# A change to a kernel

A Trainium2 kernel in raw Bass. Each change is traced through the code before it is run; then its result is given, and at the end why.

## The inputs

From the reference program:

~~~python
D_MODEL = 1024
BATCH = 1
SEQ = 512
DEPTH = 2
CTX_LEN = 256
GRID_W = 64
POOL_WINDOWS = (2, 4, 8, 16)
POOL_GROUPS = len(POOL_WINDOWS)
POOL_GROUP_DIM = D_MODEL // 8
POOL_DIM = POOL_GROUPS * POOL_GROUP_DIM
MLA_HEADS = 8
QK_NOPE = 64
QK_ROPE = 32
V_DIM = 64
Q_LORA = D_MODEL // 4
KV_LORA = D_MODEL // 8
QK_DIM = QK_NOPE + QK_ROPE
KV_OFF = POOL_DIM + Q_LORA
MIX_IN = POOL_DIM + Q_LORA + KV_LORA + QK_ROPE
MIX_OUT = POOL_DIM + MLA_HEADS * V_DIM
ROPE_THETA = 10000.0
Q_BLOCK = 128
CONV_WIDTH = 31
N_EXPERTS = 16
EXPERT_FF = D_MODEL
CAPACITY_FACTOR = 2
EPS = 1e-6
N_EVEN = (DEPTH + 1) // 2
N_ODD = DEPTH // 2
kernel_name = "hybrid_pool_mla_conformer_ecmoe_dit"
_drawn_inputs = setup_inputs
def setup_inputs(seed: int = 0) -> dict:
    key = jax.random.key(seed)
    ks = jax.random.split(key, 32)
    nrm = lambda k, shape, s: jax.random.normal(k, shape, jnp.float32) * s
    D, L = D_MODEL, DEPTH
    return {
        "x": nrm(ks[0], (BATCH, SEQ, D), 1.0),
        "c": nrm(ks[1], (BATCH, D), 1.0),
        "ctx": nrm(ks[2], (BATCH, CTX_LEN, D), 1.0),
        "c_ctx": nrm(ks[3], (D,), 1.0),
        "ada_w": nrm(ks[4], (L, D, 6 * D), 0.5 * D ** -0.5),
        "ada_b": nrm(ks[5], (L, 6 * D), 0.02),
        "norm1_g": 1.0 + nrm(ks[6], (L, D), 0.02),
        "norm2_g": 1.0 + nrm(ks[7], (L, D), 0.02),
        "mix_w_in": nrm(ks[8], (N_EVEN, D, MIX_IN), D ** -0.5),
        "pool_w": nrm(ks[9], (N_EVEN, POOL_GROUPS, POOL_GROUP_DIM, POOL_GROUP_DIM), POOL_GROUP_DIM ** -0.5),
        "pool_scale": 1.0 + nrm(ks[10], (N_EVEN, POOL_DIM), 0.1),
        "q_norm_g": 1.0 + nrm(ks[11], (N_EVEN, Q_LORA), 0.02),
        "kv_norm_g": 1.0 + nrm(ks[12], (N_EVEN, KV_LORA), 0.02),
        "w_uq": nrm(ks[13], (N_EVEN, Q_LORA, MLA_HEADS * QK_DIM), Q_LORA ** -0.5),
        "w_ukv": nrm(ks[14], (N_EVEN, KV_LORA, MLA_HEADS * (QK_NOPE + V_DIM)), KV_LORA ** -0.5),
        "mix_w_out": nrm(ks[15], (N_EVEN, MIX_OUT, D), MIX_OUT ** -0.5),
        "conv_w_pw1": nrm(ks[16], (N_ODD, D, 2 * D), D ** -0.5),
        "conv_b_pw1": nrm(ks[17], (N_ODD, 2 * D), 0.02),
        "conv_w_dw": nrm(ks[18], (N_ODD, CONV_WIDTH, D), CONV_WIDTH ** -0.5),
        "conv_b_dw": nrm(ks[19], (N_ODD, D), 0.02),
        "conv_ln_g": 1.0 + nrm(ks[20], (N_ODD, D), 0.02),
        "conv_ln_b": nrm(ks[21], (N_ODD, D), 0.02),
        "conv_w_pw2": nrm(ks[22], (N_ODD, D, D), D ** -0.5),
        "conv_b_pw2": nrm(ks[23], (N_ODD, D), 0.02),
        "router_w": nrm(ks[24], (L, D, N_EXPERTS), D ** -0.5),
        "exp_wg": nrm(ks[25], (L, N_EXPERTS, D, EXPERT_FF), D ** -0.5),
        "exp_wu": nrm(ks[26], (L, N_EXPERTS, D, EXPERT_FF), D ** -0.5),
        "exp_wd": nrm(ks[27], (L, N_EXPERTS, EXPERT_FF, D), EXPERT_FF ** -0.5),
        "final_g": 1.0 + nrm(ks[28], (D,), 0.02),
    }
def setup_inputs(seed=0):
    import zlib
    import numpy as np
    out = dict(_drawn_inputs(seed))
    spreads = {}
    factors = {'ctx': 6.266,
     'c_ctx': 2.984,
     'norm1_g': 8.0,
     'norm2_g': 6.322,
     'q_norm_g': 8.0,
     'kv_norm_g': 8.0,
     'conv_b_pw1': 28.027,
     'conv_b_dw': 26.583,
     'conv_ln_g': 37.239,
     'conv_ln_b': 53.746,
     'conv_b_pw2': 28.82,
     'final_g': 7.479}
    for name, (base, spread) in spreads.items():
        noise = np.random.default_rng([zlib.crc32(name.encode()), seed]).standard_normal(out[name].shape)
        drawn = base * np.exp(spread * noise) if base else spread * noise
        out[name] = __import__('jax').numpy.asarray(drawn.astype(out[name].dtype))
    for name, factor in factors.items():
        out[name] = (out[name] * factor).astype(out[name].dtype)
    return out
~~~

## The kernel

This version passes the check below. Parts that the changes do not touch are left out, as marked.

~~~python
import concourse.bass as bass
import numpy as np
from concourse import mybir
from contextlib import ExitStack
D = 1024
N = 512
NCTX = 256
T = N // 128
CT = NCTX // 128
KT = T + CT
K8 = D // 128
HEADS = 8
# ... lines 13 to 26 left out
HALO = CONVW // 2
# ... lines 28 to 36 left out
WINDOWS = ((0, 98), (98, 98), (196, 98), (294, 75), (369, 98), (467, 45))
# ... lines 38 to 40 left out
def window_tiles(w):
    first, size = WINDOWS[w]
# ... lines 43 to 54 left out
WINDOW_PARTS = [(w, t) for w in range(len(WINDOWS)) for t in window_tiles(w)]
# ... lines 56 to 58 left out
def conv_tables():
# ... lines 60 to 62 left out
    def rows(at):
        turn = angle * ((at[:, None] * wave) % 128)
        return np.cos(turn), np.sin(turn)
    tab = np.zeros((128, TAB_WORDS))
    for i, (w, t) in enumerate(WINDOW_PARTS):
        first, size = WINDOWS[w]
        at = t * 128 + np.arange(128) - (first - HALO)
        c, s = rows(at)
        inside = (at >= 0) & (at < size + 2 * HALO)
        tab[:, i * 128:(i + 1) * 128] = np.where(is_sin, s, c) * inside[:, None]
    c, s = rows(np.arange(WIN_ROWS))
    weight = np.where((wave == 0) | (wave == 64), 1.0, 2.0)[:, None] / 128
    tab[:, TAB_INV:TAB_INV + WIN_ROWS] = weight * c.T
    tab[:, TAB_INV + WIN_ROWS:TAB_SPEC] = weight * np.where(is_sin[:, None], s.T, -s.T)
    c, s = rows(np.arange(CONVW))
    tab[0:CONVW, TAB_SPEC:TAB_SPEC + 128] = np.where(is_sin, s, c)
    tab[0:CONVW, TAB_SPEC + 128:TAB_WORDS] = np.where(is_sin, c, s)
    return tab.astype(np.float32)
def conditioning(s):
    return [("ada", (2 * s,), "S"), ("ada", (2 * s + 1,), "S"), ("sel", (s, 0), "V"), ("sel", (s, 1), "V")]
def l0_items():
    o = [("xT", (k,), "VS"[k % 2]) for k in range(K8)]
    o += [("cT", (k,), "VS"[k % 2]) for k in range(K8 // 2)]
    o += conditioning(0) + conditioning(1)
    o += [("zlat", (4,), "V"), ("zlat", (5,), "V"), ("params", (), "V"), ("zpool", (3,), "S"), ("zlat", (0,), "V"),
          ("latT", (4,), "S"), ("zpool", (2,), "S"), ("latT", (5,), "S"), ("zlat", (1,), "V"), ("latT", (0,), "S"),
          ("zpool", (1,), "S"), ("zlat", (2,), "V"), ("latT", (1,), "S"), ("zpool", (0,), "S"), ("zlat", (3,), "V"),
          ("latT", (2,), "S"), ("poolw", (3,), "S"), ("poolw", (2,), "S"), ("poolw", (1,), "S"), ("latT", (3,), "S"),
          ("poolw", (0,), "S")]
    o += [("value", (k,), "VS"[k % 2]) for k in range(KT)]
# ... lines 93 to 115 stand in the diff
    def pair(kind, i):
        return [(kind, (i, 0), "V"), (kind, (i, 1), "V")]
    def turn(t):
        return [("h1T", (t, 0), "V"), ("h1T", (t, 1), "S")]
    def swish(w):
        return [("lnT", (w, 0), "S"), ("lnT", (w, 1), "S")]
    def glu(t, n):
        return ("pwg", (t, n), "V"), ("pwa", (t, n), "V")
    spec = [("spec", (i, h), "S") for i in range(2) for h in range(2)]
    o = turn(0) + spec
    g, a = glu(0, 0)
    o += [g] + turn(1) + [a] + turn(2)
    g, a = glu(0, 1)
    o += [g, a] + turn(3)
    for t in (1, 2):
        g, a = glu(t, 0)
        o += [g] + pair("fwd", t - 1) + [a] + pair("inv", t - 1)
        g, a = glu(t, 1)
        o += [g, a] + swish(t - 1)
    g, a = glu(3, 0)
# ... lines 136 to 150 stand in the diff
def drains(engine, through):
    return sum(e == engine for _, _, e in ITEMS[:through + 1])
SPARE = ((SLOTS, SLOTS + 1, SLOTS + 2), (15, 16, 17))
SPARE_WORK = 3
SPARED = SPARE[0] + SPARE[1] + (SPARE_WORK,)
FIRST_LOADS = (0, 1, 6, 3, 2, 4, 7, 5, 9, 8)
ORDER = ([("ada", b) for b in range(4)] + [("mixin", 0), ("mixin", 1), ("band", 0)]
         + [("ada", b) for b in range(4, 2 * EARLY)] + [("late", 0), ("late", 1), ("mixout", 0), ("mixout", 1)]
         + [("ada", b) for b in range(2 * SECTIONS - 4, 2 * SECTIONS - 2)]
         + [("moe0", n) for n in range(12 * PAIRS) if n not in SPARED]
         + [("pw1", q) for q in range(4)] + [("pw2", 0), ("pw2", 1)]
         + [("ada", b) for b in range(2 * SECTIONS - 2, 2 * SECTIONS)]
         + [("moe1", n) for n in range(12 * PAIRS) if n not in SPARED])
GRANULE = {name: g for g, name in enumerate(ORDER)}
G_MIXIN, G_BAND, G_MIXOUT, G_PW1, G_PW2 = (GRANULE[(name, 0)] for name in ("mixin", "band", "mixout", "pw1", "pw2"))
MOE_GRANULES = 12 * PAIRS
def by_quarters(j, q):
    return isinstance(j, int) and ((j == 0 and q < 2) or j == PAIRS - 1)
G_LATE = GRANULE[("late", 0)]
TWO_DMAS = set()
def arrivals(g):
    return 16 * sum(LATE if ORDER[n][0] == "late" else 1 + (n in TWO_DMAS) for n in range(g % SLOTS, g + 1, SLOTS))
def last_use(g):
    name, i = ORDER[g]
    if name == "ada":
        return place(int(i >= 2 * SECTIONS - 2), "ada", i)
    if name == "pw1":
        return place(1, ("pwg", "pwa")[i % 2], T - 1, i // 2)
    return {"mixin": place(0, "zlat", T - 1), "band": place(0, "poolw", 0), "mixout": place(0, "mix", T - 1, i),
            "pw2": place(1, "pw2", T - 1, i)}[name]
# ... lines 181 to 187 left out
def build(nc, x_in, c_in, ctx_in, cctx_in, ada_w, ada_b, norm1_g, norm2_g, mix_w_in, pool_w, pool_scale,
          q_norm_g, kv_norm_g, w_uq, w_ukv, mix_w_out, pw1, b_pw1, w_dw, b_dw, ln_g, ln_b, pw2, b_pw2,
# ... lines 190 to 195 left out
    with stack:
# ... lines 197 to 203 left out
        hT = sb("hT", [128, K8, N])
# ... lines 205 to 229 left out
        ada_rows = sb("ada_rows", [128, 2, N])
        ARENA = 11450
        arena = sb("arena", [128, ARENA])
        def carver(at):
            here = [at]
# ... lines 235 to 247 left out
        cut = carver(0)
# ... lines 249 to 273 left out
        catT = hT
        hT_flat = hT[:, :, :].rearrange("p a b -> p (a b)")
# ... lines 276 to 284 left out
        cut = carver(0)
# ... lines 286 to 292 left out
        spare = [cut(SLOT_WORDS), hT[:, :, :].rearrange("p a b -> p (a b)")]
        spare_work = arena[:, silu_g.offset:silu_g.offset + SLOT_WORDS]
        assert token_iota.offset == silu_g.offset + SLOT_WORDS
        spare_parts = [xn_flat[:, 2 * D:4 * D], g1_row[:, :], ada_rows[:, :, :].rearrange("p a b -> p (a b)")]
        ROUTE = ARENA - 224
        assert spare[0].offset + SLOT_WORDS <= arena[:, ROUTE:].offset
        cut = carver(ROUTE)
# ... lines 300 to 304 left out
        cut = carver(0)
        affT = cut(N // 2)
# ... lines 307 to 315 left out
        cut = carver(0)
# ... lines 317 to 328 left out
        dw_rows = ada_rows[:, :, :].rearrange("p a b -> p (a b)")
# ... lines 330 to 336 left out
        PS = stack.enter_context(nc.psum_tensor("PS", [128, 8, N], fp32))
# ... lines 338 to 349 left out
        drained = {"V": drained_v, "S": drained_s}
        v_chain, p_chain = sem("v_chain"), sem("p_chain")
        ssq_ready, rstd_ready, xn_ready, x_updated = map(sem, ("ssq_ready", "rstd_ready", "xn_ready", "x_updated"))
# ... lines 353 to 375 left out
        NORM = {("n1", 0): 0, "ctx": 4, ("n2", 0): 6, ("n1", 1): 10, ("n2", 1): 14, "final": 18}
# ... lines 377 to 381 left out
        def _(sp):
# ... lines 383 to 401 left out
            def load_ada(b):
                g = GRANULE[("ada", b)]
# ... lines 404 to 415 left out
            at = 0
            for v in (ln_g[0, :], ln_b[0, :], pool_scale[0, :], q_norm_g[0, :], kv_norm_g[0, :]):
                n = v.shape[0] // 128
                sp.dma_start(vec_rows[at:at + n, :], v.rearrange("(c p) -> c p", p=128)).then_inc(params_in, 16)
                at += n
            assert at == VEC_ROWS
# ... lines 422 to 458 left out
            def spare_free(l, i):
                if i == 0 and l == 0:
                    sp.wait_ge(o_done, HEADS)
                elif i == 0:
                    sp.wait_ge(drained_v, drains("V", place(1, "inv", len(WINDOWS) - 1, 1)))
                elif i == 1:
                    sp.wait_ge(filled, place(l, "logit", T - 1) + 1)
                elif i == 3 and l == 0:
                    sp.wait_ge(o_done, HEADS)
                elif i == 3:
                    sp.wait_ge(filled, place(1, "lnT", len(WINDOWS) - 1, 1) + 1)
                else:
                    sp.wait_ge(xn_saved, 16 * T * (l + 1))
                    sp.wait_ge(x_updated, 8 * l + 8)
                    sp.wait_ge(drained_v, drains("V", place(l, "sel", SECTIONS - 2 + l, 1)))
# ... lines 474 to 533 left out
            for h in range(2):
                g = G_PW2 + h
                load(g, [(slot(g).rearrange("p (k n) -> p k n", k=K8),
                          pw2[0, :, h * N:(h + 1) * N].rearrange("(k p) n -> p k n", p=128))])
# ... lines 538 to 550 left out
        def _(pe):
# ... lines 552 to 565 left out
            def ada_turn(bank, half):
                rows = ada_rows[:, :, :].rearrange("p a b -> p (a b)")
# ... lines 568 to 570 left out
            def mix_part(n, k0, k1):
                t, half = ITEMS[n][1]
# ... lines 573 to 581 left out
            def fill(n):
                l = n >= IN_L1
                kind, args, _ = ITEMS[n]
                bank, before = bank_of(n)
                if before is not None:
                    e = ITEMS[before][2]
# ... lines 588 to 592 left out
                elif kind == "ada":
# ... lines 594 to 600 left out
                elif kind == "sel":
                    drained_through(n - 1, "S")
# ... lines 603 to 614 left out
                elif kind in ("zlat", "zpool"):
# ... lines 616 to 619 left out
                    for k in range(K8):
                        if k % 4 == 0:
                            wait_granule(G_MIXIN + k // 4)
                        if kind == "zpool":
                            w = slot(G_MIXIN + k // 4)[:, (k % 4) * MIX_IN + t * 128:(k % 4) * MIX_IN + (t + 1) * 128]
                            last = nc.tensor.matmul(B, w, hT[:, k, :], start=k == 0, stop=k == K8 - 1)
                            continue
                        w = slot(G_MIXIN + k // 4)[:, (k % 4) * MIX_IN + a:(k % 4) * MIX_IN + b]
                        h = hT[:, k, t * 128:(t + 1) * 128] if t < T else hcT[:, k, (t - T) * 128:(t - T + 1) * 128]
                        last = nc.tensor.matmul(B[:, 0:b - a], h, w, start=k == 0, stop=k == K8 - 1)
                elif kind == "latT":
                    t = args[0]
                    pe.wait_ge(drained_v, drains("V", place(0, "zlat", t)))
                    if t == LAT_ORDER[0]:
                        pe.wait_ge(drained_v, drains("V", place(0, "params")))
                    row = lat[:, LAT_ORDER.index(t) % 2, :]
                    if t < T:
                        for i in range(2):
                            transpose(B[:, i * 128:(i + 1) * 128], row[:, i * 128:(i + 1) * 128])
                    transpose(B[:, 256:384], row[:, QL:QL + KVL])
                    last = transpose(B[0:64, 384:512], row[:, QL + KVL:LROW])
                elif kind == "poolw":
                    g = args[0]
                    wait_granule(G_BAND)
                    pe.wait_ge(pooled, 4 - g)
                    w = slot(G_BAND)[:, 0:4 * 128].rearrange("p (g n) -> p g n", g=4)
                    last = nc.tensor.matmul(B, w[:, g, :], diffT[:, g, :], start=True, stop=True)
                elif kind == "value":
                    kt = args[0]
                    drained_through(place(0, "latT", 3), "S")
                    pe.wait_ge(attn_w_in, 16 * 4)
# ... lines 651 to 664 stand in the diff
                    for i in range(4):
                        last = transpose(B[:, i * 128:(i + 1) * 128], rows[:, t, 4 * half + i::K8])
                elif kind == "shift":
                    pe.wait_ge(shift_ready, 1 + l)
                    last = nc.tensor.matmul(B[:, 0:EXPERTS], ones[:, :], shift_sums[:, :], start=True, stop=True)
                elif kind == "logit":
                    t = args[0]
                    drained_through(place(l, "hT", t, 1))
                    for k in range(K8):
                        last = nc.tensor.matmul(B[:, 0:EXPERTS], hT[:, k, t * 128:(t + 1) * 128],
                                                router[:, int(l), k, :], start=k == 0, stop=k == K8 - 1)
                elif kind == "affT":
                    pe.wait_ge(aff_ready, T * l + 2 * args[0] + 2)
                    for i in range(2):
                        last = transpose(B[0:EXPERTS, i * 128:(i + 1) * 128], aff[:, 2 * args[0] + i, :])
                elif kind == "slotT":
                    pe.wait_ge(ranked, 1 + l)
                    keep_warm(2)
                    pe.wait_ge(slots_ready, 1 + l)
                    for i, row in enumerate((token_row, gates)):
                        for e in range(2):
                            last = nc.tensor.matmul(B[64 * e:64 * e + 64, i * PAIRS:(i + 1) * PAIRS], row[0:EXPERTS, :],
                                                    ident[0:EXPERTS, e:EXPERTS:2], start=True, stop=True)
                elif kind == "spec":
# ... lines 689 to 692 left out
                elif kind in ("pwg", "pwa"):
                    t, c = args
                    drained_through(place(1, "h1T", t, 1))
# ... lines 696 to 698 left out
                    for k in range(K8):
                        last = nc.tensor.matmul(B, hT[:, k, t * 128:(t + 1) * 128], w[:, k, :],
                                                start=k == 0, stop=k == K8 - 1)
                elif kind == "fwd":
                    w, h = args
                    tiles = window_tiles(w)
                    pe.wait_ge(drained_v, drains("V", place(1, "pwa", tiles[-1], h)))
# ... lines 706 to 709 left out
                elif kind == "inv":
                    w, h = args
                    size = WINDOWS[w][1]
                    pe.wait_ge(drained_v, drains("V", place(1, "fwd", w, h)))
# ... lines 714 to 716 left out
                elif kind == "lnT":
                    w, i = args
                    size = WINDOWS[w][1]
# ... lines 720 to 723 left out
                elif kind == "pw2":
                    t, half = args
                    wait_granule(G_PW2 + half)
                    ends = [w for w, (first, size) in enumerate(WINDOWS) if first < (t + 1) * 128]
                    pe.wait_ge(drained_s, drains("S", place(1, "lnT", ends[-1], 1)))
                    for k in range(K8):
                        w = slot(G_PW2 + half)[:, k * N:(k + 1) * N]
                        last = nc.tensor.matmul(B, hT[:, k, t * 128:(t + 1) * 128], w, start=k == 0, stop=k == K8 - 1)
                last.then_inc(filled, 1)
            pe.wait_ge(ones_set, 2)
            for n in range(len(L0)):
                fill(n)
            drained_through(len(L0) - 1)
            S = [PS[:, 2 * b:2 * b + 2, :].rearrange("p a b -> p (a b)") for b in range(2)]
# ... lines 738 to 748 left out
            def project_keys(j):
# ... lines 750 to 752 left out
                nc.tensor.matmul(S[0][:, 0:512], wk_stage, kvT[:, 0:512], start=True, stop=True)
                nc.tensor.matmul(S[0][:, 512:768], wk_stage, kvT[:, 512:768], start=True, stop=True)\
                  .then_inc(k_projected, 1)
            def score(h, odd, qt):
# ... lines 757 to 761 left out
                for a, b in ((0, 512), (512, 768)):
                    last = nc.tensor.matmul(S[qt % 2][:, a:b], qT[:, qt * 128:(qt + 1) * 128], keys[odd][:, a:b],
                                            start=True, stop=True)
                last.then_inc(scores_ready, 1)
            def turn(h, qt):
                pe.wait_ge(exp_scaled, 4 * h + qt + 1)
                if not (isinstance(h, int) and h == 0 and qt == 0):
                    pe.wait_ge(pT_drained, 4 * h + qt)
                for k in range(KT):
                    last = transpose(PT[:, k * 128:(k + 1) * 128], exps[:, qt % 2, k * 128:(k + 1) * 128])
                last.then_inc(pT_ready, 1)
# ... lines 773 to 798 left out
            def head(h, odd, first, more, late):
                if not first:
                    turn(h - 1, 2)
# ... lines 802 to 805 left out
                if not first:
                    turn(h - 1, 3)
# ... lines 808 to 812 left out
                turn(h, 0)
# ... lines 814 to 818 left out
                turn(h, 1)
# ... lines 820 to 834 left out
            mix_part(len(L0), 0, K8 // 2)
            turn(HEADS - 1, 2)
            mix_part(len(L0), K8 // 2, K8 - 1)
            turn(HEADS - 1, 3)
            mix_part(len(L0) + 1, 0, K8 - 1)
# ... lines 840 to 842 left out
            for n in range(len(L0), IN_L1):
# ... lines 844 to 911 left out
            def pair(l, j, odd):
                g = j + PAIRS * l
                first, last_pair = (isinstance(j, int) and j == i for i in (0, PAIRS - 1))
                pe.wait_ge(xs_drained_v, g + 1)
                pe.wait_ge(xs_drained_s, g + 1)
                half_products(l, j, 0, xsT, 0, None if first else g - 1)
                half_products(l, j, 4, xsT, 2, None if first else g - 1)
                if not last_pair:
                    pe.wait_ge(silu_done, 2 * g + 2)
                    turn_rows(l, j + 1, 1 - odd)
                if not first:
                    scatter_part(g - 1, 6)
                pe.wait_ge(act_done, 2 * g + 2)
                for k in range(K8):
                    last = transpose(PS[:, 2 + k // 4, (k % 4) * 128:(k % 4 + 1) * 128], act[:, k::K8])
                    if k % 4 == 3:
                        last.then_inc(aT_filled, 1)
                if not first:
                    scatter_part(g - 1, 7)
                pe.wait_ge(aT_drained_v, g + 1)
                pe.wait_ge(aT_drained_s, g + 1)
                half_products(l, j, 8, actT, 4)
                if not first:
                    pe.wait_ge(scat_added, g * 8)
                if last_pair:
                    scatter(g)
                    pe.wait_ge(scat_added, g * 8 + 8)
            def mixture(l):
                keep_warm(3)
                turn_rows(l, 0, 0)
                pair(l, 0, 0)
                pair(l, 1, 1)
                with pe.Fori(1, PAIRS // 2 - 1, 1) as i:
                    pair(l, 2 * i, 0)
                    pair(l, 2 * i + 1, 1)
                pair(l, PAIRS - 2, 0)
                pair(l, PAIRS - 1, 1)
            drained_through(IN_L1 - 1)
            mixture(0)
            for n in range(IN_L1, len(ITEMS)):
                fill(n)
            drained_through(len(ITEMS) - 1)
            mixture(1)
        @block.scalar
        def _(act_e):
# ... lines 957 to 959 left out
            def save_rows(l, t):
                act_e.wait_ge(xn_ready, NORM[("n2", l)] + t + 1)
# ... lines 962 to 964 left out
            def load_gate(l, s, saved):
                act_e.wait_ge(gates_saved, 16 * saved)
                row, arrived = ((g1_row, g1_in), (g2_row, g2_in))[s // 3]
                act_e.dma_start(row[:, :], gates_dram[l][s // 3].unsqueeze(0).to_broadcast([128, D])).then_inc(arrived, 16)
            def drain(n):
                l = int(n >= IN_L1)
                kind, args, engine = ITEMS[n]
                B = PS[:, bank_of(n)[0], :]
                if engine == "S":
                    act_e.wait_ge(filled, n + 1)
                    if drains("S", n - 1):
                        act_e.wait_ge(drained_s, drains("S", n - 1))
                if kind == "zlat":
                    t = args[0]
                    act_e.wait_ge(filled, n + 1)
                    if t != LAT_ORDER[0]:
                        act_e.wait_ge(lat_ssq_ready, LAT_ORDER.index(t))
                    off = 0
                    if t < T:
                        sc.activation(lat_junk[:, 0:QL], B[:, 0:QL], ACT.Square, accum_out=lat_ssq[:, t, 0:1])
                        off = QL
                    sc.activation(lat_junk2, B[:, off:off + KVL], ACT.Square, accum_out=lat_ssq[:, t, 1:2])\
                      .then_inc(lat_ssq_ready, 1)
# ... lines 988 to 994 stand in the diff
                if kind == "logit":
                    t = args[0]
                    act_e.wait_ge(drained_v, drains("V", n))
                    sc.activation(shifted[:, t, :], shifted[:, t, :], ACT.Exp, accum_out=aff_cols[:, 1, t:t + 1])\
                      .then_inc(aff_exp_done, 1)
                    save_rows(l, t)
                    return
                if kind == "pwg":
                    t, c = args
                    act_e.wait_ge(drained_v, drains("V", n))
                    sig = ada_rows[:, c, :]
                    sc.activation(sig, sig, ACT.Sigmoid).then_inc(sig_done, 1)
                    return
                if kind == "sel" and args in ((2, 1), (SECTIONS - 1, 1)):
                    act_e.wait_ge(drained_v, drains("V", n))
                    save_gate(*((0, 2) if args[0] == 2 else (1, 5)))
                    return
                if kind == "sel" and args == (1, 1):
                    act_e.wait_ge(drained_v, drains("V", n))
                    act_e.wait_ge(drained_s, drains("S", n))
                    for k in (2, 3, 6, 7):
                        last = sc.activation(hcT[:, k, :], hcT[:, k, :], ACT.Identity, bias=cols[:, 0, 0, 1, k:k + 1],
                                             scale=amp[:, 0, 0, 1, k:k + 1])
                    last.then_inc(modulated_s, 1)
                    for k in range(1, K8, 2):
                        last = sc.activation(hT[:, k, :], hT[:, k, :], ACT.Identity, bias=cols[:, 0, 0, 0, k:k + 1],
# ... lines 1021 to 1023 left out
                if engine != "S":
                    return
                if kind == "ada":
                    last = sc.activation(ada_rows[:, args[0] % 2, :], B, ACT.Copy)
                elif kind == "xT":
                    last = sc.activation(hT[:, args[0], :], B, ACT.Copy)
# ... lines 1030 to 1037 left out
                elif kind == "latT":
# ... lines 1039 to 1044 left out
                    at = (t - T if t >= T else CT + t) * 128
                    sc.activation(kvT[:, at:at + 128], B[:, 256:384], ACT.Copy, scale=kvg[:, 0:1])
                    last = sc.activation(kT[64:128, at:at + 128], B[0:64, 384:512], ACT.Copy)
# ... lines 1048 to 1051 left out
                elif kind in ("hT", "h1T"):
                    t, half = args
                    if kind == "hT":
                        last = sc.activation(hT[:, 4 * half:4 * half + 4, t * 128:(t + 1) * 128],
                                             B.rearrange("p (k n) -> p k n", k=4), ACT.Copy)
                    else:
                        act_e.wait_ge(cols_ready, 1)
                        for i in range(4):
                            k = 4 * half + i
                            last = sc.activation(hT[:, k, t * 128:(t + 1) * 128], B[:, i * 128:(i + 1) * 128],
                                                 ACT.Identity, bias=cols[:, 1, 0, 0, k:k + 1],
                                                 scale=amp[:, 1, 0, 0, k:k + 1])
                elif kind == "affT":
                    last = sc.activation(affT[0:EXPERTS, :], B[0:EXPERTS, 0:N // 2], ACT.Copy)
# ... lines 1066 to 1068 left out
                elif kind == "lnT":
                    w, i = args
                    first, size = WINDOWS[w]
                    for q in range(4):
                        k = 4 * i + q
                        last = sc.activation(hT[:, k, first:first + size], B[:, 128 * q:128 * q + size], ACT.Silu,
# ... lines 1075 to 1085 left out
            for t in range(CT):
                act_e.wait_ge(ctx_arrived[t], 16)
                square(NORM["ctx"] + t, ctx_x[:, t, :], (g1_row, g2_row)[t][:, :])
            for n in range(len(L0)):
                drain(n)
            S = [PS[:, 2 * b:2 * b + 2, :].rearrange("p a b -> p (a b)") for b in range(2)]
# ... lines 1092 to 1096 left out
            def two_keys(j):
# ... lines 1098 to 1100 left out
                for odd in range(2):
                    sc.activation(keys[odd][0:NOPE, :], S[0][64 * odd:64 * odd + NOPE, 0:768], ACT.Copy)\
# ... lines 1103 to 1109 left out
            def late_rows_out(h, b):
                act_e.wait_ge(late_filled, 2 * h + b + 1)
                sc.activation(ada_rows[:, b, :], PS[:, 7, :], ACT.Copy).then_inc(late_rows, 1)
            def head(j, odd, first, more, late):
                h = 2 * j + odd
                for qt in range(T):
# ... lines 1116 to 1120 left out
                    sc.activation(exps[:, qt % 2, :], S[qt % 2][:, 0:768], ACT.Exp, bias=biases[:, qt:qt + 1],
# ... lines 1122 to 1133 left out
            act_e.wait_ge(drained_s, drains("S", len(L0) - 1))
# ... lines 1135 to 1146 left out
            for n in range(len(L0), IN_L1):
                if n == place(0, "mix", 1, 1):
# ... lines 1149 to 1157 left out
            def pair(l, j, more):
                g = j + PAIRS * l
                act_e.wait_ge(moe_used, g * 12 + 4)
                for half in range(2):
                    sc.activation(silu_g[:, half, :], PS[:, half, :], ACT.Silu).then_inc(silu_done, 1)
                act_e.wait_ge(aT_filled, g * 2 + 2)
                sc.activation(actT[:, 4:8, :].rearrange("p a b -> p (a b)"), PS[:, 3, :], ACT.Copy)\
                  .then_inc(aT_drained_s, 1)
                if more:
                    gathered(l, g + 1)
            def mixture(l):
                gathered(l, PAIRS * l)
                with act_e.Fori(0, PAIRS - 1, 1) as j:
                    pair(l, j, True)
# ... lines 1172 to 1174 left out
                pair(l, PAIRS - 1, False)
            mixture(0)
            load_gate(1, 2, 3)
            for t in range(T):
                act_e.wait_ge(scat_added, 8 * PAIRS - 8 + 2 * t + 2)
                square(NORM[("n1", 1)] + t, x[:, t, :], xn[:, t, :])
            for n in range(IN_L1, len(ITEMS)):
                drain(n)
            load_gate(1, 5, 4)
            mixture(1)
            for t in range(T):
                act_e.wait_ge(scat_added, 16 * PAIRS - 8 + 2 * t + 2)
                square(NORM["final"] + t, x[:, t, :], xn[:, t, :])
        @block.vector
        def _(dve):
            v = nc.vector
            chain = Chain(dve, v_chain)
            def normalise(m, dst, src):
                dve.wait_ge(rstd_ready, m + 1)
                v.tensor_scalar(dst, src, rstd[:, m:m + 1], None, ALU.mult).then_inc(xn_ready, 1)
            def amplitude(l, norm, samples=1):
                for i in range(samples):
                    last = v.scalar_tensor_tensor(amp[:, l, norm, i, :], cols[:, l, 3 * norm + 1, i, :], 1.0,
                                                  ng[:, l, norm, :], ALU.add, ALU.mult)
                return last
            cols_flat = cols[:, :, :, :, :].rearrange("p a b v k -> p (a b v k)")
            bias_flat = ada_bias[:, :, :, :].rearrange("p a b k -> p (a b k)")
            def section_cols(n):
                return cols_flat[:, bass.ds(n * 2 * K8, 2 * K8)].rearrange("p (v k) -> p v k", v=2)
            def section_sum(n, half, B):
                parts = B.rearrange("p (k i v c) -> p v k i c", k=4, i=4, v=2)[:, :, :, :, 0]
                return v.tensor_reduce(section_cols(n)[:, :, 4 * half:4 * half + 4], parts, AX.X, ALU.add)
            def section_bias(n):
# ... lines 1208 to 1214 stand in the diff
                dve.wait_ge(drained_v, drains("V", place(l, "pw2" if l else "mix", t, half)))
                if l:
                    dve.wait_ge(bias_added, t + 1)
                v.tensor_tensor(x[:, t, half * N:(half + 1) * N], x[:, t, half * N:(half + 1) * N], tmp, ALU.add)\
                 .then_inc(x_updated, 1)
            def fold_router(l):
                r = router[:, l, :, :]
                chain(v.tensor_tensor(shift_parts[:, :, :], r, cols[:, l, 3, 0, :].unsqueeze(2).to_broadcast([128, K8, EXPERTS]),
                                      ALU.mult))
                v.tensor_tensor(r, r, amp[:, l, 1, 0, :].unsqueeze(2).to_broadcast([128, K8, EXPERTS]), ALU.mult)
                v.tensor_reduce(shift_sums[:, :], shift_parts[:, :, :].rearrange("p k e -> p e k"), AX.X, ALU.add)\
                 .then_inc(shift_ready, 1)
            def choose(l):
                dve.wait_ge(drained_s, drains("S", place(l, "affT", 0)))
                rounds = CAP // 8
                src = affT[0:LISTS, :]
                for r in range(rounds):
                    top = best[0:LISTS, 8 * r:8 * r + 8]
                    chain(v.max(top, src))
                    if r == rounds - 3:
                        v.tensor_copy(ranked_mark[:, :], minus_half[:, :]).then_inc(ranked, 1)
                    rest = left[r % 2][0:LISTS, :]
                    if r < rounds - 1:
                        v.match_replace(rest, top, src, -1.0).then_inc(v_chain, 1)
# ... lines 1239 to 1255 left out
            def window_means(g):
# ... lines 1257 to 1260 left out
                dve.wait_ge(drained_s, drains("S", place(0, "zpool", g)))
# ... lines 1262 to 1271 left out
                for at, first, n in ((EDGE_AT[g], 0, width // 2), (EDGE_AT[g] + width // 2, N - width // 2 + 1, width // 2 - 1)):
                    if n:
                        chain(v.tensor_tensor(sums[:, first:first + n], sums[:, first:first + n], edges[:, at:at + n],
                                              ALU.mult))
                v.scalar_tensor_tensor(diffT[:, g, :], sums, 1.0 / width, u[:, 8:8 + N], ALU.mult, ALU.subtract)                 .then_inc(pooled, 1)
            def drain(n):
                l = int(n >= IN_L1)
                kind, args, engine = ITEMS[n]
                B = PS[:, bank_of(n)[0], :]
                if engine != "V":
                    return
                dve.wait_ge(filled, n + 1)
                if n:
                    dve.wait_ge(drained_v, drains("V", n - 1))
                if kind == "params":
                    last = v.tensor_copy(vecT[:, :], B[:, 0:VEC_ROWS])
                elif kind == "sel":
# ... lines 1289 to 1300 left out
                    dve.wait_ge(drained_v, drains("V", n))
                    if s == 1:
                        for i, ks in ((1, (0, 1, 4, 5)), (0, range(0, K8, 2))):
                            for k in ks:
                                part = (hT, hcT)[i][:, k, :]
# ... lines 1306 to 1309 left out
                elif kind == "xT":
                    last = v.tensor_copy(hT[:, args[0], :], B)
# ... lines 1312 to 1314 left out
                elif kind == "zlat":
# ... lines 1316 to 1319 left out
                    if seq >= 2:
                        dve.wait_ge(filled, place(0, "latT", LAT_ORDER[seq - 2]) + 1)
# ... lines 1322 to 1345 left out
                elif kind in ("mix", "pw2"):
                    t, half = args
                    residual(l, t, half, B)
                    if half and t == 0:
                        normalise(NORM[("n2", l)], xn[:, 0, :], x[:, 0, :])
                    return
                elif kind == "hT":
                    t, half = args
                    last = v.tensor_copy(hT[:, 4 * half:4 * half + 4, t * 128:(t + 1) * 128],
                                         B.rearrange("p (k n) -> p k n", k=4))
                elif kind == "h1T":
                    t, half = args
                    for i in range(4):
                        k = 4 * half + i
                        last = v.tensor_scalar(hT[:, k, t * 128:(t + 1) * 128], B[:, i * 128:(i + 1) * 128],
                                               amp[:, 1, 0, 0, k:k + 1], cols[:, 1, 0, 0, k:k + 1],
                                               ALU.mult, ALU.add)
                elif kind == "affT":
                    v.tensor_copy(affT[32:LISTS, :], B[0:EXPERTS, 0:N // 2]).then_inc(drained_v, 1)
                    dve.wait_ge(drained_v, drains("V", n))
                    choose(l)
                    return
                elif kind == "shift":
                    last = v.tensor_copy(shift_row[:, :], B[:, 0:EXPERTS])
                elif kind == "logit":
                    t = args[0]
                    m = NORM[("n2", l)] + t
# ... lines 1373 to 1387 left out
                elif kind == "slotT":
# ... lines 1389 to 1392 left out
                elif kind == "pwg":
                    t, c = args
                    last = v.tensor_tensor(ada_rows[:, c, :], B, pw1_rows[:, 1, c * N:(c + 1) * N], ALU.add)
                elif kind == "pwa":
# ... lines 1397 to 1402 left out
                    last = v.tensor_tensor(u, u, ada_rows[:, c, :], ALU.mult)
                elif kind == "fwd":
                    w, h = args
                    if w:
                        dve.wait_ge(filled, place(1, "inv", w - 1, h) + 1)
                    else:
                        dve.wait_ge(drained_s, drains("S", place(1, "spec", 1, 1)))
# ... lines 1410 to 1412 left out
                elif kind == "inv":
                    w, h = args
                    size = WINDOWS[w][1]
                    if w >= 2:
                        dve.wait_ge(filled, place(1, "lnT", w - 2, 1) + 1)
# ... lines 1418 to 1423 left out
                    if h == 1:
                        dve.wait_ge(drained_v, drains("V", n))
# ... lines 1426 to 1437 left out
            for t in range(CT):
                normalise(NORM["ctx"] + t, ctx_x[:, t, :], ctx_x[:, t, :])
            for n in range(len(L0)):
                drain(n)
                if ITEMS[n][:2] in POOLED:
                    window_means(POOLED[ITEMS[n][:2]])
            S = [PS[:, 2 * b:2 * b + 2, :].rearrange("p a b -> p (a b)") for b in range(2)]
# ... lines 1445 to 1462 left out
            def head(h, first, more, late):
                for qt in range(T):
# ... lines 1465 to 1471 left out
                    v.reduce_max(maxima[:, qt:qt + 1], S[qt % 2][:, 0:768], AX.X).then_inc(max_step, 1)
# ... lines 1473 to 1500 left out
            for n in range(len(L0), IN_L1):
# ... lines 1502 to 1513 left out
            def scattered_last(l):
                for t in range(T):
# ... lines 1516 to 1519 left out
                    elif l == 0:
                        normalise(NORM[("n1", 1)] + t - 1, xn[:, t - 1, :], x[:, t - 1, :])
            def pair(l, j, first, more):
                g = j + PAIRS * l
                if not first:
                    scattered(g - 1, range(6))
                dve.wait_ge(moe_used, g * 12 + 8)
                for half in range(2):
                    dve.wait_ge(silu_done, g * 2 + half + 1)
                    v.tensor_tensor(act[:, half * N:(half + 1) * N], silu_g[:, half, :], PS[:, 2 + half, :], ALU.mult)\
                     .then_inc(act_done, 1)
                if not first:
                    scattered(g - 1, (6,))
                dve.wait_ge(aT_filled, g * 2 + 1)
                v.tensor_copy(actT[:, 0:4, :].rearrange("p a b -> p (a b)"), PS[:, 2, :]).then_inc(aT_drained_v, 1)
                if more:
                    gathered(l, g + 1)
                if not first:
                    scattered(g - 1, (7,))
                v.tensor_scalar(hot, token_iota, token_col[:, bass.ds(j, 1)], None, ALU.is_equal).then_inc(hot_built, 1)
                dve.wait_ge(moe_used, g * 12 + 12)
                for half in range(2):
                    v.scalar_tensor_tensor(y_rows[:, half * N:(half + 1) * N], PS[:, 4 + half, :],
                                           gate_col[:, bass.ds(j, 1)], g2_row[:, half * N:(half + 1) * N],
                                           ALU.mult, ALU.mult).then_inc(y_done, 1)
                if not more:
                    scattered_last(l)
            def mixture(l):
# ... lines 1548 to 1550 left out
                pair(l, 0, True, True)
                with dve.Fori(1, PAIRS - 1, 1) as j:
                    pair(l, j, False, True)
                pair(l, PAIRS - 1, False, False)
            dve.wait_ge(drained_v, drains("V", IN_L1 - 1))
            mixture(0)
            dve.wait_ge(cols_ready, 1)
            normalise(NORM[("n1", 1)] + T - 1, xn[:, T - 1, :], x[:, T - 1, :])
            for n in range(IN_L1, len(ITEMS)):
                drain(n)
            dve.wait_ge(drained_v, drains("V", len(ITEMS) - 1))
            mixture(1)
            dve.wait_ge(final_in, 16)
            for t in range(T):
                m = NORM["final"] + t
# ... lines 1566 to 1569 left out
        def _(pool):
            p = nc.gpsimd
            chain = Chain(pool, p_chain)
            def reciprocal_root(m):
                pool.wait_ge(ssq_ready, m + 1)
                chain(p.tensor_scalar(ms[:, m:m + 1], ssq[:, m:m + 1], 1.0 / D, EPS, ALU.mult, ALU.add))
                p.tensor_tensor(rstd[:, m:m + 1], ms[:, m:m + 1], minus_half[:, :], ALU.pow).then_inc(rstd_ready, 1)
            pool.wait_ge(ones_set, 2)
            for m in range(6):
                reciprocal_root(m)
            pool.wait_ge(filled, place(0, "cT", K8 // 2 - 1) + 1)
            for i in range(2):
                for at in (0, 8 + N):
                    p.memset(u_padded[:, i, at:at + 8], 0.0).then_inc(pads_set, 1)
# ... lines 1584 to 1606 left out
            def stage_two_heads(j):
# ... lines 1608 to 1612 left out
                if isinstance(j, int):
                    pool.wait_ge(drained_v, drains("V", len(L0) - 1))
                    pool.wait_ge(drained_s, drains("S", len(L0) - 1))
# ... lines 1616 to 1618 left out
            ukv_heads = ukv.rearrange("p (h e) -> p h e", h=HEADS)
            stage_two_heads(0)
            with pool.Fori(1, HEADS // 2, 1) as j:
                stage_two_heads(j)
            def gather_rows(l):
                p.iota(token_iota, [[1, N]], base=0, channel_multiplier=0, allow_small_or_imprecise_dtypes=True)\
                 .then_inc(iota_set, 1)
                pool.wait_ge(xn_saved, 16 * T * (l + 1))
                pool.wait_ge(drained_v, drains("V", place(l, "slotT")))
                for j in range(PAIRS):
                    if j >= 2:
                        pool.wait_ge(xs_filled, 2 * (PAIRS * l + j - 2) + 2)
                    p.indirect_dma_start(xs_rows[j % 2], None, xn_dram[l],
                                         bass.IndirectOffsetOnAxis(ap=token_at[:, j:j + 1], axis=0))\
                     .then_inc(rows_in[j % 2], 16)
            for t in range(T):
                reciprocal_root(NORM[("n2", 0)] + t)
            gather_rows(0)
            for t in range(T):
                reciprocal_root(NORM[("n1", 1)] + t)
            pool.wait_ge(bias_in, 16)
            pool.wait_ge(g1_in, 32)
            chain(p.tensor_tensor(bias_row, bias_row, g1_row[:, :], ALU.mult))
            pool.wait_ge(xn_ready, NORM[("n1", 1)] + T)
            for t in range(T):
                p.tensor_tensor(x[:, t, :], x[:, t, :], bias_row, ALU.add).then_inc(bias_added, 1)
            for w, (first, size) in enumerate(WINDOWS):
                if w == len(WINDOWS) - 1:
                    reciprocal_root(NORM[("n2", 1)])
                pool.wait_ge(ln_stats_done, w + 1)
                chain(p.tensor_scalar(ln_ms[0:size, :], ln_mv[0:size, 1:2], 1.0, EPS, ALU.mult, ALU.add))
                p.tensor_tensor(ln_rstd[0:size, :], ln_ms[0:size, :], minus_half[0:size, :], ALU.pow)\
                 .then_inc(ln_rstd_done, 1)
            for t in range(1, T):
                reciprocal_root(NORM[("n2", 1)] + t)
            gather_rows(1)
            for t in range(T):
                reciprocal_root(NORM["final"] + t)
_INS = ["x", "c", "ctx", "c_ctx", "ada_w", "ada_b", "norm1_g", "norm2_g", "mix_w_in", "pool_w", "pool_scale",
        "q_norm_g", "kv_norm_g", "w_uq", "w_ukv", "mix_w_out", "conv_w_pw1", "conv_b_pw1", "conv_w_dw", "conv_b_dw",
        "conv_ln_g", "conv_ln_b", "conv_w_pw2", "conv_b_pw2", "router_w", "exp_wg", "exp_wu", "exp_wd", "final_g"]
def tables():
    import numpy as np
    small = np.zeros((128, 194), np.float32)
    small[:, 0:128] = np.eye(128, dtype=np.float32)
    small[:, 128:192] = np.arange(64, dtype=np.float32)
    small[0::32, 192] = 1.0
    small[16::32, 193] = 1.0
    tok = np.arange(N)
    inv = (1.0 / (10000.0 ** (np.arange(0, 16, 2, dtype=np.float32) / 16))).astype(np.float32)
    pos = np.stack([tok // 64, tok % 64], 1).astype(np.float32)
    ang = (pos[:, :, None] * inv).astype(np.float32)
    cos = np.repeat(np.cos(ang)[:, :, None, :], 2, axis=2).reshape(N, ROPE).astype(np.float32)
    sin = (np.repeat(np.sin(ang)[:, :, None, :], 2, axis=2)
           * np.array([-1.0, 1.0])[None, None, :, None]).reshape(N, ROPE).astype(np.float32)
    rope = np.zeros((128, N + 2 * T * ROPE), np.float32)
    rope[64:96, 0:N] = cos.T
    rope[96:128, 0:N] = sin.T
    rope[:, N:N + T * ROPE] = cos.reshape(T, 128, ROPE).transpose(1, 0, 2).reshape(128, T * ROPE)
    rope[:, N + T * ROPE:] = sin.reshape(T, 128, ROPE).transpose(1, 0, 2).reshape(128, T * ROPE)
    band = np.zeros((128, 4, 5, 128), np.float32)
# ... lines 1680 to 1694 left out
    arrays, args = {}, []
# ... lines 1696 to 1702 left out
~~~

## The check

Each version is built for the chip and then run in the instruction-level simulator with its race detector on. The run must end, and the outputs must be finite and agree with the reference within bounds. A version can fail by a data race, a semaphore race, a deadlock, NaN or inf, wrong values, a read of memory that it has not written, or a refusal by the build. The simulator fills memory that was never written with NaN and refuses most reads of bytes that still belong to an earlier tile.

## Change 1, to the kernel above

~~~diff
--- before.py
+++ after.py
@@ -93,23 +93,16 @@
     for s in range(2, EARLY):
         o += conditioning(s)
     return o
-def product_and_route(kind):
-    o = []
-    for t in range(T):
-        o += [(kind, (t, 0), "V")]
-        if t == T - 1:
-            o += [("affT", (0,), "S")]
-        if t:
-            o += [("hT", (t - 1, 0), "V"), ("hT", (t - 1, 1), "S")]
-        o += [(kind, (t, 1), "V")]
-        if t == 1:
-            o += [("shift", (), "V")]
-        if t:
-            o += [("logit", (t - 1,), "V")]
-    o += [("hT", (T - 1, 0), "V"), ("hT", (T - 1, 1), "S"), ("logit", (T - 1,), "V")]
-    o += [("affT", (1,), "V")]
+def product_and_route(kind, opened=()):
+    def turn(t):
+        return [("hT", (t, 0), "V"), ("hT", (t, 1), "S")]
+    def logit(t):
+        return [("logit", (t,), "V")]
+    o = [(kind, (t, 0), "V") for t in range(T)] + [(kind, (0, 1), "V"), (kind, (1, 1), "V")] + turn(0) + [("shift", (), "V")]
+    o += [(kind, (2, 1), "V")] + turn(1) + logit(0) + turn(2) + logit(1)
+    o += [(kind, (3, 1), "V"), ("affT", (0,), "S")] + logit(2) + turn(3) + logit(3) + [("affT", (1,), "V")]
     ada, sel = (conditioning(EARLY + LATE + (kind == "pw2"))[i:i + 2] for i in (0, 2))
-    return o + ada + [("slotT", (), "V")] + sel
+    return [item for item in o if item not in opened] + ada + [("slotT", (), "V")] + sel
 def mix_items():
     return product_and_route("mix")
 def conv_items():
@@ -136,15 +129,19 @@
     o += [g] + pair("fwd", 2) + [a] + pair("inv", 2)
     g, a = glu(3, 1)
     o += [g] + pair("fwd", 3) + swish(2) + [a] + pair("inv", 3) + pair("fwd", 4)
-    o += [("pw2", (0, 0), "V")] + swish(3) + pair("inv", 4) + pair("fwd", 5)
-    o += [("pw2", (0, 1), "V")] + pair("inv", 5) + swish(4) + [("pw2", (1, 0), "V")] + swish(5)
-    return o + product_and_route("pw2")[3:]
+    opened = [("pw2", at, "V") for at in ((0, 0), (1, 0), (0, 1))]
+    o += opened[:1] + swish(3) + pair("inv", 4) + pair("fwd", 5)
+    o += opened[1:2] + pair("inv", 5) + swish(4) + opened[2:] + swish(5)
+    return o + product_and_route("pw2", opened)
 L0, MIX, CONV = l0_items(), mix_items(), conv_items()
 ITEMS = L0 + MIX + CONV
 IN_L1 = len(L0) + len(MIX)
 PLACES = {(n >= IN_L1, kind, args): n for n, (kind, args, _) in enumerate(ITEMS)}
 def place(layer, kind, *args):
     return PLACES[(layer == 1, kind, args)]
+def updates(layer, t, half=1):
+    kind = ("mix", "pw2")[layer]
+    return 8 * layer + sum(item[0] == kind for item in ITEMS[:place(layer, kind, t, half) + 1])
 def bank_of(n):
     start = max(s for s in (0, len(L0), IN_L1) if s <= n)
     return (n - start) % NB, n - NB if n - NB >= start else None
@@ -651,14 +648,14 @@
                     w = ukv.rearrange("p (h e) -> p h e", h=HEADS)[:, :, NOPE:NOPE + VD]
                     last = nc.tensor.matmul(B, kvT[:, kt * 128:(kt + 1) * 128], w, start=True, stop=True)
                 elif kind == "mix":
-                    if args[0]:
+                    if n >= len(L0) + 2:
                         mix_part(n, 0, K8 - 1)
                     pe.wait_ge(o_done, HEADS)
                     last = mix_part(n, K8 - 1, K8)
                 elif kind in ("hT", "h1T"):
                     t, half = args
                     if kind == "hT":
-                        pe.wait_ge(x_updated, 8 * l + 2 * t + 2)
+                        pe.wait_ge(x_updated, updates(int(l), t))
                     else:
                         pe.wait_ge(xn_ready, NORM[("n1", 1)] + t + 1)
                     rows = x if kind == "hT" else xn
@@ -988,7 +985,7 @@
                     return
                 if kind in ("mix", "pw2") and args[1] == 1:
                     t = args[0]
-                    act_e.wait_ge(x_updated, 8 * l + 2 * t + 2)
+                    act_e.wait_ge(x_updated, updates(l, t))
                     m = NORM[("n2", l)] + t
                     square(m, x[:, t, :], xn[:, t, :])
                     return
@@ -1208,7 +1205,10 @@
                 return v.tensor_tensor(section_cols(n), section_cols(n),
                                        bias_flat[:, bass.ds(n * K8, K8)].unsqueeze(1).to_broadcast([128, 2, K8]), ALU.add)
             def residual(l, t, half, B):
-                tmp = ada_rows[:, half, :]
+                mine = updates(l, t, half)
+                tmp = ada_rows[:, mine % 2, :]
+                if mine > 8 * l + 1:
+                    dve.wait_ge(x_updated, mine - 1)
                 if t == 0 and half == 0:
                     dve.wait_ge(g1_in, 16 * (l + 1))
                 v.tensor_tensor(tmp, B, g1_row[:, half * N:(half + 1) * N], ALU.mult).then_inc(drained_v, 1)
~~~

### Trace

**Step 1. The diff, hunk by hunk.**
- `product_and_route` gets a new order and an `opened` list. It alters PSUM bank numbers (by item index) and all `filled`/`drained_*` counts.
- `conv_items`: the early pw2 products become (0,0), (1,0), (0,1), and (0,1) moves behind `pair("inv", 5)` and `swish(4)`.
- New `updates(layer, t, half)`: the value of `x_updated` after that product.
- PE `mix`: the prefill test is now by index, `n >= len(L0) + 2`.
- PE `hT`, and the ACT square: they wait on `updates(l, t)`.
- DVE `residual`: `tmp` alternates by update number, plus a wait on `x_updated`.

**Step 2. The two lists.** Layer 0: mix (0,0), (1,0), (2,0), (3,0), (0,1), (1,1), hT0, shift, (2,1), hT1, logit0, hT2, logit1, (3,1), affT0, logit2, hT3, logit3, affT1. `updates` gives 1, 2, 3, 4, 5, 6, 7, 8 in that order. Layer 1 drops the three opened tuples, which match as `("pw2", at, "V")`, and continues (2,0), (3,0), (1,1), hT0 and so on. The values are (0,0)=9, (1,0)=10, (0,1)=11, (2,0)=12, (3,0)=13, (1,1)=14, (2,1)=15, (3,1)=16. The total is 8 per layer, so SP's `x_updated, 8 * l + 8` keeps its meaning.

**Step 3. Is half 0 in x when tile t is squared or transposed?** For layer 0, tile 0: (0,0) is update 1 and (0,1) is update 5, and the wait is for 5. Tile 1 waits for 6, tile 3 for 8. In layer 1, tile 1 waits for 14, after 10. In every tile half 1 is later than half 0, and each residual waits for the previous update, so the count is ordered. The value is right.

**Step 4. `tmp`.** Update m uses `ada_rows[:, m % 2, :]`. From the third update of a layer on, its last user is update m-2, whose add is covered by `dve.wait_ge(x_updated, mine - 1)`. The first one, m = 1, takes row 1, where late conditioning rows stood. PE read those before the product whose `filled` the drain waits for, and TensorE completes matmuls in program order. For m = 9, row 1 held the gate of pwa (3,1). That drain is a V item before pw2 (0,0), and `dve.wait_ge(drained_v, drains("V", n - 1))` closes it.

**Step 5. Prefilled products.** At the end of attention, before its last product, PE issues `mix_part(len(L0), ...)` and `mix_part(len(L0) + 1, ...)`, now (0,0) and (1,0). `mix_part` takes `t, half = ITEMS[n][1]`. Under the old test, (1,0) would get its first seven k steps again. The new test skips exactly those two and prefills from (2,0) on. The counts agree.

**Step 6. catT aliases hT.** Is a column of catT overwritten before the product of half 1 reads it? hT(t) writes columns t*128 to t*128+127. hT0 follows (0,1), hT1 follows (1,1), hT2 follows (2,1), hT3 follows (3,1). The fill of hT waits for `updates(l, t)`, which needs those products drained. For pw2 the printed read is `hT[:, k, t * 128:(t + 1) * 128]`, likewise by tile. The catT read itself is in left-out lines.

**Step 7. pw2 inputs.** (1,0) needs windows with first < 256, so w = 2, and `swish(2)` stands earlier. (2,0) needs w = 4 and (3,0) needs w = 5; both follow `swish(5)`. (0,1) needs w = 1. PE does not wait on a later item here.

**Step 8. affT and logits.** affT0 waits for `aff_ready` of 2 in layer 0, and logits 0 and 1 precede it. affT1 follows logits 2 and 3. logit(t) follows hT(t) throughout.

**Step 9. GpSimd's fixed order against the moved pw2 (0,1).** The Pool loop over windows is unchanged:
`if w == len(WINDOWS) - 1: reciprocal_root(NORM[("n2", 1)])`, then `pool.wait_ge(ln_stats_done, w + 1)`, then the power with `ln_rstd_done`.
At w = 5 Pool first does `pool.wait_ge(ssq_ready, m + 1)` with m = 14, so it needs `ssq_ready` of 15. That is the square of tile 0, issued by ACT at item pw2 (0,1) after `act_e.wait_ge(x_updated, updates(1, 0))` = 11. Update 11 is the DVE residual of pw2 (0,1).

**Step 10. The order on DVE.** Before the change: pw2 (0,1), whose drain ends in `normalise(NORM[("n2", l)], ...)`, came before inv (5,0) and (5,1). Pool's root before window 5 fitted that order. After the change DVE drains pw2 (1,0), inv (5,0), inv (5,1), and only then pw2 (0,1). Its queue is FIFO, so update 11 cannot pass inv (5,1).

**Step 11. Does DVE wait for window 5's `ln_rstd_done` inside inv (5,1)?** The lines after `if h == 1:` are partly left out. What can be inferred: window rows need a per-row factor `ln_rstd[0:size, :]` before `lnT` turns them. ACT's lnT drain works on turned data, with channels on partitions, so it cannot apply a per-row factor through a `[128, 1]` scale. lnT items are S items and DVE returns at once from them; its pw2 branch holds no layer-norm step; ACT's code before `if engine != "S"` has no branch for inv. That leaves DVE's inv branch as the place that uses the factor, and with no later window for w = 5, in inv (5,1) itself. It would have to wait for `ln_rstd_done` of 6.

**Step 12. The values at the stop.** DVE in inv (5,1) has published `ln_stats_done` = 6 and waits for `ln_rstd_done` = 6, which stands at 5. Pool waits for `ssq_ready` = 15, which stands at 14. ACT waits for lnT 4 and then for `x_updated` = 11, which stands at 10. DVE alone can raise that, behind inv (5,1). PE can fill ahead but raises none of these. The cycle is Pool, ACT, DVE, Pool, whatever the timing.

**Step 13. Remaining places.** `last_use` for mixout and pw2 still names (3, i), the last user of each half. Spare loads into g1_row and ada_rows wait for all eight updates. Neither adds a fault.

**Step 14. Weighing.** The counts, `tmp` rows and aliases hold as far as printed. The moved pw2 (0,1) conflicts with Pool's unmoved root, and this stops the kernel on every schedule in the last convolution window. The main inferred link is DVE's wait in the left-out lines. The forecast is a hang.

Verdict before the run: it deadlocks (chance of passing: 7 in 100).

### Result

The version deadlocked.

~~~text
DeadlockException: Deadlock detected!
simulate(): machine quiescent with 27 timeline(s) still parked — deadlock:
  core 0 I-316: parked on SemWait { wait: SyncWait { sync_type: semaphore, id: 130, ant_name: Some("filled"), wait_mode: sem_ge_imm, wait_value: Some(150), wait_reg: None }, receive_overhead_ns: 0 }
  core 0 I-3205: parked on SemWait { wait: SyncWait { sync_type: semaphore, id: 195, ant_name: Some("ln_ready"), wait_mode: sem_ge_imm, wait_value: Some(6), wait_reg: None }, receive_overhead_ns: 29 }
  core 0 I-5016: parked on SemWait { wait: SyncWait { sync_type: semaphore, id: 138, ant_name: Some("x_updated"), wait_mode: sem_ge_imm, wait_value: Some(11), wait_reg: None }, receive_overhead_ns: 8 }
  core 0 I-6220: parked on SemWait { wait: SyncWait { sync_type: semaphore, id: 194, ant_name: Some("ln_rstd_done"), wait_mode: sem_ge_imm, wait_value: Some(6), wait_reg: None }, receive_overhead_ns: 7 }
[cut]
~~~

## Trying a fix

Steps 9 to 12 found it: the line with `ln_rstd_done` at 6 is DVE in inv (5,1), and `x_updated` at 11 is ACT's square. Pool's `ssq_ready` wait at 15 is not printed before the cut. Pool's root must follow window 5.

~~~diff
--- before.py
+++ after.py
@@ -1644,11 +1644,9 @@
                 p.tensor_tensor(x[:, t, :], x[:, t, :], bias_row, ALU.add).then_inc(bias_added, 1)
             for w, (first, size) in enumerate(WINDOWS):
-                if w == len(WINDOWS) - 1:
-                    reciprocal_root(NORM[("n2", 1)])
                 pool.wait_ge(ln_stats_done, w + 1)
                 chain(p.tensor_scalar(ln_ms[0:size, :], ln_mv[0:size, 1:2], 1.0, EPS, ALU.mult, ALU.add))
                 p.tensor_tensor(ln_rstd[0:size, :], ln_ms[0:size, :], minus_half[0:size, :], ALU.pow)\
                  .then_inc(ln_rstd_done, 1)
-            for t in range(1, T):
+            for t in range(T):
                 reciprocal_root(NORM[("n2", 1)] + t)
             gather_rows(1)
~~~

Pool now raises `ln_rstd_done` to 6 before it waits for `ssq_ready` at 15, so DVE can leave inv (5,1), make update 11 and release ACT's square. Pool then supplies `rstd_ready` of 15 to the normalise in pw2 (0,1). All four roots keep their order and counts. The later layer-1 items were never reached, so a race there, in left-out lines, is the remaining risk; layer 0 ran the same route order. Chance of passing: 87 in 100.

The patched version passed the check.

The pass confirms that moving the root of tile 0 behind the window loop cures the cycle; the patched version was not run on a chip. The patch keeps that root and its wait, only later in GpSimd's order, and keeps the whole change. "layer 0 ran the same route order" holds from (1,1) on; ahead of that, layer 1 alone has (0,1) before (2,0), because `conv_items` places the three opened products itself. The try's place for `ln_rstd_done` rests on left-out lines.

## Why change 1 failed

The deciding rule comes from the code: each engine issues its waits in program order, and the item list fixes DVE's order but not GpSimd's window loop. Before the change pw2 (0,1) preceded inv (5,0), which protected the same GpSimd lines. A chip would likely hang too: the Trainium skill's page on debugging hangs names unsatisfiable semaphore waits as a cause, and nothing in the cycle depends on timing.

The trace in hindsight. Steps 9 to 12 decided it, with step 9 finding GpSimd's root ahead of window 5, and they hold.

Step 11 inferred DVE's wait from left-out lines. The message shows a wait for that count without naming its engine, and the pass of the patched version supports the inference. The value 14 of `ssq_ready` follows from the norm table and is not shown in the message. Steps 4 and 6 rest partly on left-out reads; the patched version keeps those lines, so its pass answers them for the simulator.

Two side remarks say too much. Step 1 has all `filled` and `drained_*` counts altered, but the items of `L0` stand before every moved item and keep theirs. Step 3 says that each residual waits for the previous update, but `if mine > 8 * l + 1` exempts the first of each layer. Neither bears on the hang.

To carry over. When an item moves in a list that several engines follow, check each engine whose order is written by hand outside the list (here GpSimd's window loop). List its waits in order, and confirm that the producer of each one does not now stand behind something that same engine has yet to release.
